# A change to a kernel

A Trainium2 kernel in raw Bass. Each change is traced through the code before it is run; then its result is given, and at the end why.

## The inputs

From the reference program:

~~~python
D_MODEL = 1024
BATCH = 1
SEQ = 256
DEPTH = 2
HEAD_DIM = 64
Q_BLOCK = 128
ROPE_THETA = 10000.0
NORM_EPS = 1e-6
A_HEADS = 8
A_KV_HEADS = 2
IDX_HEADS = 4
IDX_DIM = 64
DSA_TOPK = 256
B_HEADS = 8
B_KV_HEADS = 2
SWA_WINDOW = 128
C_HEADS = 8
C_KV_HEADS = 2
CMP_STRIDE = 16
CMP_LEN = 2 * CMP_STRIDE
CMP_HIDDEN = 128
SLC_BLOCK = 64
SLC_TOPN = 16
NSA_WINDOW = 512
D_HEADS = 8
Q_LORA = 256
KV_LORA = 128
NOPE_DIM = 64
ROPE_DIM = 32
V_DIM = 64
N_EVEN = (DEPTH + 1) // 2
N_ODD = DEPTH // 2
AB_SPLITS = (A_HEADS * HEAD_DIM, A_KV_HEADS * HEAD_DIM, A_KV_HEADS * HEAD_DIM, IDX_HEADS * IDX_DIM, IDX_DIM, IDX_HEADS, A_HEADS * HEAD_DIM, B_HEADS * HEAD_DIM, B_KV_HEADS * HEAD_DIM, B_KV_HEADS * HEAD_DIM, B_HEADS * HEAD_DIM)
AB_COLS = sum(AB_SPLITS)
AB_WIDTH = (A_HEADS + B_HEADS) * HEAD_DIM
CD_SPLITS = (C_HEADS * HEAD_DIM,) + (C_KV_HEADS * HEAD_DIM,) * 6 + (C_HEADS * 3, C_HEADS * HEAD_DIM, Q_LORA, KV_LORA, ROPE_DIM, D_HEADS * V_DIM)
DEPTH_2 = 1
N_MOD = 6
def setup_inputs(seed=0):
    out = dict(first_inputs(seed))
    for name, value in second_inputs(seed + 1).items():
        if name != "x":
            out[name + "_2"] = value
    return out
def setup_inputs(seed=0):
    import zlib
    import numpy as np
    out = dict(_drawn_inputs(seed))
    spreads = {}
    factors = {'a_qk_norm': 8.0,
     'a_kidx_norm': 3.982,
     'b_qk_norm': 8.0,
     'b_sinks': 64.0,
     'cd_norm': 4.69,
     'c_q_norm': 8.0,
     'c_k_norm': 8.0,
     'c_cmp_pe': 4.367,
     'd_q_lat_norm': 8.0,
     'd_kv_lat_norm': 7.853,
     'd_nope_norm': 8.0,
     'd_rope_norm': 8.0,
     'norm1_g_2': 40.739,
     'lambda_q1_2': 8.0,
     'lambda_k1_2': 8.0,
     'lambda_q2_2': 3.318,
     'lambda_k2_2': 8.0,
     'subln_g_2': 200.0,
     'pool_scale_2': 4.389,
     'norm2_g_2': 24.718,
     'b_router_group_2': 44.443,
     'b_router_expert_2': 48.363,
     'final_g_2': 25.505}
    for name, (base, spread) in spreads.items():
        noise = np.random.default_rng([zlib.crc32(name.encode()), seed]).standard_normal(out[name].shape)
        drawn = base * np.exp(spread * noise) if base else spread * noise
        out[name] = jnp.asarray(drawn.astype(out[name].dtype))
    for name, factor in factors.items():
        out[name] = (out[name] * factor).astype(out[name].dtype)
    return out
~~~

## The kernel

This version passes the check below. Parts that the changes do not touch are left out, as marked.

~~~python
import math
from contextlib import ExitStack
import numpy as np
import concourse.bass as bass
from concourse import mybir
P = 128
D = 1024
SEQ = 256
NT = SEQ // P
KD = D // P
HD = 64
NEG = -1.0e30
REMOVED = -3.0e38
EPS = 1e-6
TOPK_ROUNDS = min(256, SEQ // 4) // 8
N_CMP = SEQ // 16 - 1
NE = 32
FC = 4
CAP = 32
# ... lines 20 to 57 left out
SM, SM_N = offsets(SMALL_SIZES)
# ... lines 59 to 64 left out
def build(nc, x, ab_w, ab_out_w, cd_w, cmp_w1, cmp_w2, uq_w, ukv_w, cd_out_w, ada_w, ada_b, in_w, pool_mt, pool_w,
          router_w, out_w, norm_rows, gate_w, up_w, down_w, consts, smalls, out):
    F32, BF16, U8 = mybir.dt.float32, mybir.dt.bfloat16, mybir.dt.uint8
    ALU, ACT, AX = mybir.AluOpType, mybir.ActivationFunctionType, mybir.AxisListType
    ctx = ExitStack()
    with ctx:
# ... lines 71 to 88 left out
        def upto(name, n):
            return sem(name), before_stage.get(name, 0) + n
        def sem(name):
            name = stage_of.get(name, name)
            if name not in made:
                made[name] = ctx.enter_context(nc.semaphore("s_" + name))
            return made[name]
        ring = [sb(f"ring{i}", [P, SLOT]) for i in range(SLOTS)]
        X = sb("X", [P, NT, D])
        hT = sb("hT", [P, KD, SEQ])
        Y = sb("Y", [P, NT, AB_N])
        MOD = sb("MOD", [P, 6, D])
# ... lines 101 to 104 left out
        SMB = sb("SMB", [P, SM_N])
# ... lines 106 to 108 left out
        st = sb("st", [P, 64])
        st2 = sb("st2", [P, 64])
        rs = sb("rs", [P, 64])
        mhalf = sb("mhalf", [P, 64])
        mx = sb("mx", [P, 24 * 4])
# ... lines 114 to 125 left out
        rt = sb("rt", [P, NT, 5, 36])
        share = sb("share", [P, P])
        RW = sb("RW", [P, KD, 36])
        cs = sb("cs", [P, 2, KD])
        WT = sb("WT", [P, NT, NE])
        banks = ctx.enter_context(nc.psum_tensor("banks", [P, 8, 512], F32))
        bank = [banks[:, i, :] for i in range(8)]
        MK = sb("MK", [P, NT, NE])
        PM = sb("PM", [P, NT, NE])
        crowd = sb("crowd", [P, 1], mybir.dt.int32)
        zerob = sb("zerob", [P, 512], BF16)
        extra = sb("extra", [P, D])
        def const(name, rows=P):
            a, n = CO[name]
            return C[0:rows, a:a + n]
        def small(name, rows=P):
            a, n = SM[name]
            return SMB[0:rows, a:a + n]
        ident = const("ident")
# ... lines 145 to 162 left out
        def part(a, n, k=1):
            return qt_flat[:, a:a + n].rearrange("p (k n) -> p k n", k=k)
# ... lines 165 to 169 left out
        ones = qt_flat[:, 2688:2816]
# ... lines 171 to 173 left out
        SEL, SW, SWT = spare(0), spare(256), spare(512)
# ... lines 175 to 177 left out
        def add_cols(tag, w, total, some=None, k=KD):
# ... lines 179 to 239 left out
        hT_flat = hT[:, :, :].rearrange("p k n -> p (k n)")
# ... lines 241 to 298 left out
        def _(sp):
            def load_x(t):
                sp.dma_start(X[:, t, :], x[t * P:(t + 1) * P, :]).then_inc(sem(f"ld_x{t}"), 16)
            load_x(0)
            sp.dma_start(C[:, 0:P], consts[:, 0:P]).then_inc(sem("ld_id"), 16)
            sp.dma_start(SMB[:, 0:KD], smalls[:, 0:KD]).then_inc(sem("ld_col"), 16)
            load_x(1)
            for i, (name, parts, _) in enumerate(chunks):
                if name == "abin1":
                    sp.dma_start(C[:, P:CO_N], consts[:, P:CO_N]).then_inc(sem("ld_c"), 16)
                    sp.dma_start(SMB[:, KD:SM_N], smalls[:, KD:SM_N]).then_inc(sem("ld_s"), 16)
                if i >= SLOTS:
                    s, n = chunks[i - SLOTS][2]
                    sp.wait_ge(*upto(s, n))
                for off, n, k, src in parts:
                    dst = ring[i % SLOTS][:, off:off + n].rearrange("p (k n) -> p k n", k=k)
                    sp.dma_start(dst, src).then_inc(sem(f"slot{i % SLOTS}"), 16)
                if name == "abin5":
                    sp.dma_start(mod_flat[:, 0:3584], ada_b[:, 0:3584]).then_inc(sem("ld_b"), 16)
                    sp.dma_start(RW[:, :, :], router_w.rearrange("(p k) n -> p k n", k=KD)).then_inc(sem("ld_r"), 16)
                if name == "cdout1":
                    sp.wait_ge(*upto("dq_T", 8))
                    sp.dma_start(mod_flat[:, 3584:5120], ada_b[:, 3584:5120]).then_inc(sem("ld_b"), 16)
                if name == "win0":
                    sp.wait_ge(*upto("pv", U0[3]))
                    sp.dma_start(mod_flat[:, 5120:6144], ada_b[:, 5120:6144]).then_inc(sem("ld_b"), 16)
            srcs = [lambda e: gate_w[bass.ds(e, 1), :, :].rearrange("e (p k) f -> p (e k) f", k=KD),
                    lambda e: up_w[bass.ds(e, 1), :, :].rearrange("e (p k) f -> p (e k) f", k=KD),
                    lambda e: down_w[bass.ds(e, 1), :, :].rearrange("e (p c) n -> p (e c) n", c=FC)]
            def load_expert(j, e):
# ... lines 329 to 334 stand in the diff
                    sp.wait_ge(*upto("pv", U0[4]))
                    gate2 = gate_w[2:3, :, :].rearrange("e (p k) f -> p (e k) f", k=KD)
# ... lines 337 to 342 stand in the diff
            sp.wait_ge(*upto("moe_xn", NT))
            sp.dma_start(mod_flat[:, D:5 * D].rearrange("p (k n) -> p k n", k=KD), srcs[1](2)).then_inc(sem("ahead1"), 16)
            def load_pairs(slot_free):
# ... lines 346 to 351 left out
                with sp.Fori(2, NE // 2 - 1) as i:
# ... lines 353 to 358 left out
                for j in (2, 3, 4, 5):
                    slot_free(j, NE - 4 + j // 3)
                    load_expert(j, NE - 2 + j // 3)
            def load_gathered(j, e, freed_by):
                sp.wait_ge(*upto("g_down" if j % 3 == 2 else "g_gu", freed_by + 1))
                load_expert(j, e)
            def dense_free(j, e):
                if j % 3 < 2:
                    sp.wait_ge(*upto("gu_mm", e * FC + FC))
                else:
                    sp.wait_ge(*upto("down_mm", e + 1))
# ... lines 370 to 383 stand in the diff
                load_gathered(5, 3, 1)
                for j in (3, 4, 5):
                    load_gathered(j, 5, 1 if j == 3 else 3)
                for e in range(6, NE - 2):
                    for j in range(3):
                        load_gathered(3 * (e % 2) + j, e, e - 2)
                for e in (NE - 2, NE - 1):
                    for j in range(2):
                        load_gathered(3 * (e % 2) + j, e, e - 2)
                load_gathered(2, NE - 2, NE - 4)
                sp.wait_ge(*upto("g_down", NE - 2))
                down = srcs[2](NE - 1)
                for half in range(2):
                    sp.dma_start(ring[eslot(5)][:, 2048 * half:2048 * half + 2048].rearrange("p (k n) -> p k n", k=2),
# ... lines 398 to 400 left out
            for t in range(NT):
                for c in range(2):
                    sp.wait_ge(*upto("out", 2 * t + c + 1))
                    sp.dma_start(out[t * P:(t + 1) * P, 512 * c:512 * c + 512], X[:, t, 512 * c:512 * c + 512])\
                      .then_inc(sem("st"), 16)
            sp.wait_ge(*upto("st", 32 * NT))
# ... lines 407 to 413 left out
        def _(pool):
            pool.memset(mhalf[:, :], -0.5).then_inc(sem("half"), 1)
            pool.wait_ge(*upto("half", 1))
            for n, (name, a, k) in enumerate(ROOTS):
                r = N_CMP if name == "kc" else P
                pool.wait_ge(*upto("ms", n + 1))
                pool.tensor_tensor(rs[0:r, a:a + k], st2[0:r, a:a + k], mhalf[0:r, a:a + k], ALU.pow)\
                    .then_inc(sem("root"), 1)
                if name == "dh1":
                    for t in range(NT):
# ... lines 424 to 426 left out
                        pool.tensor_tensor(q3, q3, small("gain_dq").unsqueeze(1).to_broadcast([P, 8, 96]), ALU.mult)\
                            .then_inc(sem("l_gain"), 1)
                        pool.tensor_tensor(k3[:, :, 0:64], k3[:, :, 0:64],
                                           small("gain_dk").unsqueeze(1).to_broadcast([P, 8, 64]), ALU.mult)\
                            .then_inc(sem("l_gain"), 1)
        @block.scalar
# ... lines 433 to 438 stand in the diff
                if col is None:
                    act.activation(hT[:, 0:4, ts], bank[4 + 2 * t][:, :].rearrange("p (k n) -> p k n", k=4), ACT.Copy)\
                       .then_inc(sem(tag + "_Ta"), 1)
                    return
                a = SM[col][0]
                for k in range(4):
                    ins = act.activation(hT[:, k, ts], bank[4 + 2 * t][:, k * P:(k + 1) * P], ACT.Copy,
                                         scale=SMB[:, a + k:a + k + 1])
                ins.then_inc(sem(tag + "_Ta"), 1)
            def evac_cols(tag, total, own=None):
                for c in range(-(-total // 512)):
                    n = min(512, total - 512 * c)
# ... lines 451 to 459 left out
            def squares_of_x(name, t):
                sumsq(X[:, t, :], st[:, t:t + 1], name + "_ss", Y[:, t, D:2 * D])
            exps = [0]
            def exp_unit(u):
# ... lines 464 to 468 left out
                scale = 96 ** -0.5 if kind == "D" else 0.125
                for h in range(4):
                    act.activation(PB[:, u % 2, h * K:(h + 1) * K], score_of(u, h), ACT.Exp,
                                   bias=nmx[:, 4 * u + h:4 * u + h + 1], scale=scale,
                                   accum_out=sm[:, 4 * u + h:4 * u + h + 1]).then_inc(sem("exp"), 1)
                if kind == "B":
                    act.activation(sk[:, 4 * u:4 * u + 4], sk[:, 4 * u:4 * u + 4], ACT.Exp).then_inc(sem("sinkexp"), 1)
            def evac_PT(u):
# ... lines 477 to 481 left out
                act.activation(PTB[:, u % 2, 0:nb, :], banks[:, b:b + nb, :], ACT.Copy).then_inc(sem("ptA"), 1)
# ... lines 483 to 499 left out
            act.activation(cs[:, 1, :], small("c_col"), ACT.Silu).then_inc(sem("c_e"), 1)
# ... lines 501 to 506 left out
            def query_squares(c, t, squares):
                act.wait_ge(*upto("abin_mm", 2 * c + t + 1))
                act.activation(squares, bank[t][:, :], ACT.Square).then_inc(sem("ab_sq"), 1)
                take_ab(c, t)
            for t in range(NT):
                act.wait_ge(*upto("abin_mm", t + 1))
                act.activation(scrA[:, 512 + 64 * t:576 + 64 * t], bank[t][:, AB["ki"]:AB["ki"] + 64], ACT.Square,
                               accum_out=st[:, 32 * t:32 * t + 1])
# ... lines 515 to 517 left out
            for t in range(NT):
                act.wait_ge(*upto("abin_mm", t + 3))
                act.activation(scrA[:, 256 + P * t:384 + P * t], bank[t][:, 0:128], ACT.Square).then_inc(sem("ab_sq"), 1)
# ... lines 521 to 523 left out
            act.activation(QT[:, 10:12, :], bank[4][:, :], ACT.Copy).then_inc(sem("abi_Ta"), 1)
            act.wait_ge(*upto("abi_T", 2))
            act.activation(QT[:, 12, :], bank[5][:, 0:256], ACT.Copy).then_inc(sem("abi_Ta"), 1)
# ... lines 527 to 531 left out
            act.wait_ge(*upto("ms", ROOT["abk1"]))
# ... lines 533 to 535 left out
            act.activation(QT[:, 8:10, :], bank[4][:, :], ACT.Copy).then_inc(sem("abB_Ta"), 1)
            for i in range(2):
                act.wait_ge(*upto("abB_T", 2 + i))
                act.activation(QT[:, 4 + 2 * i:6 + 2 * i, :], bank[5 + i][:, :], ACT.Copy).then_inc(sem("abB_Ta"), 1)
# ... lines 540 to 542 left out
            for i in range(2):
                act.wait_ge(*upto("abA_T", 1 + i))
                act.activation(QT[:, 2 * i:2 * i + 2, :], bank[2 + i][:, :], ACT.Copy).then_inc(sem("abA_Ta"), 1)
# ... lines 546 to 572 left out
            act.activation(tmp[:, 0:128], bank[5][:, 0:128], ACT.Copy).then_inc(sem("cmp_c"), 1)
            def take_queries(t):
                act.wait_ge(*upto("cdin_mm", 4 + t + 1))
                act.activation(scrA[:, 1024 + 512 * t:1536 + 512 * t], bank[t][:, :], ACT.Square).then_inc(sem("qc_sq"), 1)
# ... lines 577 to 584 left out
            for half in range(2):
                act.wait_ge(*upto("ukv_mm", half + 1))
                b3 = bank[2 + half][:, :].rearrange("p (h d) -> p h d", h=4)
                act.activation(Dk[:, 0, :].rearrange("p (h d) -> p h d", h=8)[:, 4 * half:4 * half + 4, 0:64],
                               b3[:, :, 0:64], ACT.Copy).then_inc(sem("d_a"), 1)
                act.activation(Dv[:, 0, 256 * half:256 * half + 256].rearrange("p (h d) -> p h d", h=4),
                               b3[:, :, 64:128], ACT.Copy).then_inc(sem("d_a"), 1)
            act.wait_ge(*upto("kc_raw", 1))
            act.activation(kcv[0:N_CMP, 2, :], kcv[0:N_CMP, 0, :], ACT.Square).then_inc(sem("kc_sq"), 1)
            act.wait_ge(*upto("uq_mm", 1))
            act.activation(Dq[0][:, 0:512], bank[7][:, :], ACT.Copy).then_inc(sem("d_a"), 1)
            act.wait_ge(*upto("uq_mm", 2))
            for t in range(NT):
                act.activation(Dq[t][:, 512:768], bank[2][:, 256 * t:256 * t + 256], ACT.Copy).then_inc(sem("d_a"), 1)
            def square_latents(t):
                act.activation(Dsq[:, t, 0:768], Dq[t], ACT.Square).then_inc(sem("d_sq"), 1)
# ... lines 601 to 610 left out
            act.activation(QT[:, 4:6, :], bank[4][:, :], ACT.Copy).then_inc(sem("cdc_Ta"), 1)
            act.wait_ge(*upto("cdc_T", 3))
            act.activation(QT[:, 2:4, :], bank[7][:, :], ACT.Copy).then_inc(sem("cdc_Ta"), 1)
# ... lines 614 to 623 left out
            def turned_compressed():
                for t in range(NT):
                    act.wait_ge(*upto("c_T", t + 1))
                    act.activation(scrB[:, P * t:P * t + P], bank[4 + t][:, 0:P], ACT.Copy).then_inc(sem("c_Ta"), 1)
# ... lines 628 to 643 left out
            act.activation(lam[:, 2:4], lam[:, 0:2], ACT.Exp).then_inc(sem("lam_e"), 1)
            for t in range(NT):
                act.wait_ge(*upto("cdout_x", 3 + t))
                squares_of_x("e1", t)
                turned_rows("e1x", t)
            for c in evac_cols("win", 2048):
                pass
            for j in range(0, 4, 2):
                act.wait_ge(*upto("eq_T", j + 1))
                act.activation(QT[:, 2 * j:2 * j + 2, :], bank[4 + j % 4][:, :], ACT.Copy).then_inc(sem("eq_Ta"), 1)
            def heads_squared(t):
                act.wait_ge(*upto("post", U0[3] + 2 * t + 2))
                act.activation(Y[:, t, 2048:2560], Y[:, t, 0:512], ACT.Square)\
                   .then_inc(sem("esub_sq"), 1)
            attention(3, lambda u: heads_squared(0) if u == U0[3] + 2 else None)
# ... lines 659 to 673 stand in the diff
                    if c == 0 and not first:
                        act.wait_ge(*upto("hid", e * FC))
                    act.activation(sig[:, c, :], bank[c][:, 0:SEQ], ACT.Silu).then_inc(sem("hid_e"), 1)
            def take_tokens(q, half):
                act.wait_ge(*upto("g_x", 2 * q + half + 3))
                act.wait_ge(*upto("g_gu", 4 * q))
                act.activation(XG[:, 4 * half:4 * half + 4, :],
                               bank[3 * half][:, :].rearrange("p (k n) -> p k n", k=4), ACT.Copy).then_inc(sem("g_xc"), 1)
# ... lines 682 to 686 left out
            def take_hidden(e):
# ... lines 688 to 690 left out
                act.activation(HG, hidden_psum(e // 4)[:, 0:128], ACT.Copy).then_inc(sem("g_hc"), 1)
            act.wait_ge(*upto("g_x", 1))
            act.activation(GX[:, 0:512], bank[0][:, :], ACT.Copy).then_inc(sem("g_rowa"), 1)
            act.wait_ge(*upto("g_x", 3))
# ... lines 695 to 716 left out
        def _(v):
            count = {}
            def go(ins, name):
                ins.then_inc(sem(name), 1)
                count[name] = count.get(name, 0) + 1
            def link(ins, name="dve"):
                go(ins, name)
                v.wait_ge(*upto(name, count[name]))
            roots = [0]
            def means(k, scale, rws=P, a=0, eps=EPS):
                go(v.tensor_scalar(st2[0:rws, a:a + k], st[0:rws, a:a + k], scale, eps, ALU.mult, ALU.add), "ms")
            def rooted():
                roots[0] += 1
                v.wait_ge(*upto("root", roots[0]))
# ... lines 731 to 733 left out
            def turned_rows(tag, t, col=None):
                v.wait_ge(*upto(tag + "_T", 2 * t + 2))
                dst = hT[:, 4:8, t * P:(t + 1) * P]
                src = bank[5 + 2 * t][:, :].rearrange("p (k n) -> p k n", k=4)
                if col is None:
                    go(v.tensor_copy(dst, src), tag + "_Tv")
                else:
                    a = SM[col][0]
                    go(v.tensor_tensor(dst, src, bc_dim(SMB[:, a + 4:a + 8], 4, P), ALU.mult), tag + "_Tv")
# ... lines 743 to 756 left out
            def add_x(tag, j, gate=None, scale=None):
                c, t = j // 2, j % 2
                cols = slice(512 * c, 512 * c + 512)
                v.wait_ge(*upto(tag + "_mm", j + 1))
                src = bank[j % 4][:, :]
                if gate is not None:
                    link(v.tensor_tensor(tmp[:, :], src, MOD[:, gate, cols], ALU.mult))
                    src = tmp[:, :]
                link(v.tensor_tensor(X[:, t, cols], X[:, t, cols], src, ALU.add), tag + "_x")
                if scale is not None:
                    link(v.tensor_tensor(Y[:, t, cols], X[:, t, cols], MOD[:, scale, cols], ALU.mult))
            def add_and_norm(tag, name, turned, gate=None, rows_=None, col=None, beside=lambda n: None):
                scale = None if rows_ is None else rows_[0]
                for j in range(3):
                    add_x(tag, j, gate, scale)
                    beside(j)
                scale_x(name, 0, rows_)
                beside(3)
                turned_rows(turned, 0, col)
                beside(4)
                add_x(tag, 3, gate, scale)
                beside(5)
                scale_x(name, 1, rows_)
                beside(6)
                turned_rows(turned, 1, col)
# ... lines 782 to 799 left out
            def max_unit(u):
# ... lines 801 to 804 left out
                scale = 96 ** -0.5 if kind == "D" else 0.125
# ... lines 806 to 868 left out
            def weigh(c, ks=range(KD)):
                if ks[0] == 0:
                    arrived(v, f"ada{c}")
                    if c > 1:
                        v.wait_ge(*upto("ada_s", c - 1))
# ... lines 874 to 882 left out
            def ada(c):
                v.wait_ge(*upto("ada_s", c + 1))
# ... lines 885 to 1060 left out
                go(v.tensor_scalar(m0[:, 3:7], s0[:, 3:7], 1.0 / HD, EPS, ALU.mult, ALU.add), "ms")
# ... lines 1062 to 1233 left out
            for t in range(NT):
                v.wait_ge(*upto("pool_y", t + 1))
                go(v.tensor_tensor(Y[:, t, 512:1024], bank[6 + t][:, :], small("pool_scale"), ALU.mult), "pool_yv")
            attention(3, last_during, expert_rows)
# ... lines 1238 to 1288 stand in the diff
                with v.Fori(0, NE) as e:
                    for c in range(FC):
                        v.wait_ge(*upto("hid_e", e * FC + (c + 1)))
                        v.tensor_tensor(hid[:, c, :], sig[:, c, :], bank[c][:, SEQ:2 * SEQ], ALU.mult).then_inc(sem("hid"), 1)
                    v.wait_ge(*upto("down_mm", e + 1))
                    for j in range(4):
                        t, c = j // 2, j % 2
                        a = yacc[t][:, 512 * c:512 * c + 512]
                        v.scalar_tensor_tensor(out=a, in0=bank[4 + j][:, :], scalar=WT[:, t, bass.ds(e, 1)], in1=a,
                                               op0=ALU.mult, op1=ALU.add).then_inc(sem("acc"), 1)
                v.wait_ge(*upto("acc", 4 * NE))
            def quad(a, q):
                return a[:, :, 4 * q:4 * q + 4].unsqueeze(3).to_broadcast([P, NT, 4, CAP])
# ... lines 1302 to 1314 stand in the diff
            def hidden(e):
                v.wait_ge(*upto("g_sig", e + 1))
                if e > 0:
                    v.wait_ge(*upto("g_ht", e))
                v.tensor_tensor(HID, SIG, bank[1][64:128, 0:256], ALU.mult).then_inc(sem("g_hid"), 1)
            def outputs(e):
# ... lines 1321 to 1324 left out
                for c in range(4):
                    ins = v.tensor_tensor(YE[CAP * s:CAP * s + CAP, 256 * c:256 * c + 256], bank[2][CAP * c:CAP * c + CAP, 0:256],
                                          MOD[CAP * s:CAP * s + CAP, 5, 256 * c:256 * c + 256], ALU.mult)
                ins.then_inc(sem("g_ye"), 1)
            def turned(q):
                v.wait_ge(*upto("g_swt", q + 1))
# ... lines 1331 to 1349 stand in the diff
                for e in range(NE):
                    q = e // 4
                    if e < NE - 1:
                        hidden(e)
                    if e == NE - 2:
                        hidden(NE - 1)
                    if e % 4 == 0:
                        turned(q)
                        if q + 1 < QUADS:
                            select(q + 1)
                            spread(q + 1)
                    outputs(e)
                for t in range(NT):
                    o = slice(2 * t, 2 * t + 1)
                    v.wait_ge(*upto("sum_ss", 2 * t + 2))
                    go(v.tensor_scalar(st2[:, t:t + 1], st[:, o], st[:, 2 * t + 1:2 * t + 2], D * EPS, ALU.add, ALU.add), "ms")
                    rooted()
                    for c in range(2):
                        cols = slice(512 * c, 512 * c + 512)
                        v.scalar_tensor_tensor(out=X[:, t, cols], in0=bank[4 + 2 * t + c][:, :], scalar=rs[:, t:t + 1],
                                               in1=MOD[:, 0, cols], op0=ALU.mult, op1=ALU.mult).then_inc(sem("out"), 1)
# ... lines 1371 to 1386 left out
        def _(pe):
# ... lines 1388 to 1406 left out
            def rows_copied(tag, t):
                pe.wait_ge(*upto(tag + "_Ta", t + 1))
                pe.wait_ge(*upto(tag + "_Tv", t + 1))
# ... lines 1410 to 1427 left out
            def normed_rows(name, tag, chunk=None):
                def ready(t):
                    pe.wait_ge(*upto(name + "_xn", t + 1))
                    if t == 1 and chunk is not None:
                        pe.wait_ge(*upto("ada_v", chunk + 1))
                    turn_rows(tag, 0, t)
                    rows_copied(tag, t)
                return ready
# ... lines 1436 to 1522 left out
            def ada_sum(c):
# ... lines 1524 to 1526 left out
                pe.matmul(ada_bank(c)[:, :], share[:, :], ada_acc(c), start=True, stop=True).then_inc(sem("ada_s"), 1)
# ... lines 1528 to 1632 left out
            pe.matmul(bank[6][:, 0:64], tmp[:, 0:128], const("fold"), start=True, stop=True).then_inc(sem("cmp_t"), 1)
# ... lines 1634 to 1686 left out
            def compressed():
                pe.wait_ge(*upto("vc_own", 1))
                for t in range(NT):
                    pe.wait_ge(*upto("c_exp", t + 1))
                    pe.transpose(bank[4 + t][:, 0:P], tmp[:, P * t:P * t + P], ident).then_inc(sem("c_T"), 1)
# ... lines 1692 to 1746 left out
            def third_outputs(t):
                if t == 1:
                    pe.wait_ge(*upto("ada_v", 12))
                pe.wait_ge(*upto("esub", t + 1))
# ... lines 1751 to 1768 stand in the diff
                expert_landed(pe, e, s, i, 1)
                for c in range(FC):
                    if not first:
                        pe.wait_ge(*upto("hid", e * FC + (c - 3)))
                    for w, a in ((wg, 0), (wu, SEQ)):
                        for k in range(KD):
                            ins = pe.matmul(bank[c][:, a:a + SEQ], w(k)[:, c:512:FC], hT[:, k, :],
# ... lines 1776 to 1780 left out
                for c in range(FC):
                    pe.wait_ge(*upto("hid", e * FC + (c + 1)))
                    for j in range(4):
                        ins = pe.matmul(bank[4 + j][:, :], hid[:, c, (j // 2) * P:(j // 2 + 1) * P],
# ... lines 1785 to 1800 stand in the diff
                    for t in range(NT):
                        ins = pe.matmul(bank[3 * half][:, P * k:P * k + P], Y[:, t, 4 * half + k:D:KD], SEL[:, t, :],
                                        start=(t == 0), stop=(t == NT - 1))
                ins.then_inc(sem("g_x"), 1)
# ... lines 1805 to 1859 left out
            def turn_spread(q):
                pe.wait_ge(*upto("g_sw", q + 1))
                pe.wait_ge(*upto("g_xc", q * 2 + 1))
                for t in range(NT):
                    ins = pe.transpose(bank[0][:, P * t:P * t + P], SW[:, t, :], ident)
                ins.then_inc(sem("g_swt"), 1)
            def add_outputs(q, last=False):
                pe.wait_ge(*upto("g_swc", q + 1))
                pe.wait_ge(*upto("g_ye", q * 4 + 4))
                for j in range(4):
                    ins = pe.matmul(bank[4 + j][:, :], SWT[:, j // 2, :], YE[:, 512 * (j % 2):512 * (j % 2) + 512],
                                    start=False, stop=last)
                    if last:
# ... lines 1873 to 1885 stand in the diff
                    for k in range(4):
                        ins = pe.transpose(bank[3 * half][:, P * k:P * k + P], GX[:, 4 * half + k:D:KD], ident)
                    ins.then_inc(sem("g_x"), 1)
            def four_experts(q):
                for s in range(4):
# ... lines 1891 to 1897 left out
                        gather(q + 1, s - 1)
                    turn_hidden(q, s)
# ... lines 1900 to 1906 stand in the diff
                four_experts(0)
                with pe.Fori(1, QUADS - 1) as q:
                    four_experts(q)
# ... lines 1910 to 2008 left out
~~~

## The check

Each version is built for the chip and then run in the instruction-level simulator with its race detector on. The run must end, and the outputs must be finite and agree with the reference within bounds. A version can fail by a data race, a semaphore race, a deadlock, NaN or inf, wrong values, a read of memory that it has not written, or a refusal by the build. The simulator fills memory that was never written with NaN and refuses most reads of bytes that still belong to an earlier tile. The race detector takes semaphore waits and drains, with what follows from them, as order. Queue order serves between TensorE's matmuls and transposes, except in the row-tile case below; on another engine it does not order a compute instruction's write after an earlier compute instruction's read, whatever the distance. It also counts as data races, when nothing orders them, two engines on one PSUM bank and 32-partition quadrant, reads included; two matmuls from different row tiles of one tiling mode into one bank and quadrant; and two Pool instructions in which different Q7 cores both read or both write the same 16 partitions, the cores being counted from each operand's start partition. A wait on an engine's compute instruction covers its earlier compute instructions. Most reads of SBUF or PSUM bytes last written under another tensor's name are refused, padding included.

## Change 1, to the kernel above

~~~diff
--- before.py
+++ after.py
@@ -329,6 +329,7 @@
                 k = KD if j % 3 < 2 else FC
                 sp.dma_start(ring[eslot(j)][:, :].rearrange("p (k n) -> p k n", k=k), srcs[j % 3](e))\
                   .then_inc(sem(f"slot{eslot(j)}"), 16)
+            gate3, down2 = srcs[0](3), srcs[2](2)
             for j in range(6):
                 if j == 4:
                     sp.wait_ge(*upto("pT", U0[4]))
@@ -337,6 +338,12 @@
                     for half, dst in enumerate((scrA, scrB)):
                         sp.dma_start(dst.rearrange("p (k n) -> p k n", k=4), gate2[:, 4 * half:4 * half + 4, :])\
                           .then_inc(sem("ahead0"), 16)
+                    sp.dma_start(Y[:, :, D:2 * D].rearrange("p t (k n) -> p t k n", k=2),
+                                 gate3[:, 4:8, :].rearrange("p (t k) n -> p t k n", t=2)).then_inc(sem("ahead3"), 16)
+                    sp.wait_ge(*upto("ada_s", 12))
+                    sp.dma_start(extra[:, :].unsqueeze(1), down2[:, 3:4, :]).then_inc(sem("ahead2"), 16)
+                    sp.wait_ge(*upto("esub", 2))
+                    sp.dma_start(SMB[:, KD:KD + D].unsqueeze(1), down2[:, 2:3, :]).then_inc(sem("ahead2"), 16)
                 s, n = chunks[NFRONT - SLOTS + j][2]
                 sp.wait_ge(*upto(s, n))
                 load_expert(j, j // 3)
@@ -370,14 +377,9 @@
             sp.wait_ge(*upto("flag", 1))
             crowded = sp.value_load(crowd[0:1, 0:1], min_val=0, max_val=1)
             with sp.If(crowded == 0):
-                gate3, down2 = srcs[0](3), srcs[2](2)
+                sp.dma_start(hT_flat.rearrange("p (k n) -> p k n", k=4), gate3[:, 0:4, :]).then_inc(sem("ahead3"), 16)
                 sp.wait_ge(*upto("x_in", 2))
                 sp.dma_start(X[:, :, :], down2[:, 0:2, :]).then_inc(sem("ahead2"), 16)
-                sp.dma_start(SMB[:, KD:KD + D].unsqueeze(1), down2[:, 2:3, :]).then_inc(sem("ahead2"), 16)
-                sp.dma_start(extra[:, :].unsqueeze(1), down2[:, 3:4, :]).then_inc(sem("ahead2"), 16)
-                sp.dma_start(hT_flat.rearrange("p (k n) -> p k n", k=4), gate3[:, 0:4, :]).then_inc(sem("ahead3"), 16)
-                sp.dma_start(Y[:, :, D:2 * D].rearrange("p t (k n) -> p t k n", k=2),
-                             gate3[:, 4:8, :].rearrange("p (t k) n -> p t k n", t=2)).then_inc(sem("ahead3"), 16)
                 for j in range(3):
                     load_gathered(j, 4, 0)
                 load_gathered(4, 3, 1)
@@ -433,6 +435,16 @@
         def _(act):
             def sumsq(src, dst, name, scratch):
                 act.activation(scratch, src, ACT.Square, accum_out=dst).then_inc(sem(name), 1)
+            def turned_last(t, half):
+                act.wait_ge(*upto("mx_T", 2 * t + half + 1))
+                act.activation(hT[:, 4 * half:4 * half + 4, t * P:(t + 1) * P],
+                               bank[6 * t + half][:, :].rearrange("p (k n) -> p k n", k=4), ACT.Copy)\
+                   .then_inc(sem("mx_Tv" if half else "mx_Ta"), 1)
+            def last_squares(t, c):
+                n = 2 * t + c
+                act.wait_ge(*upto("wout_x", 2 * c + t + 1))
+                act.activation(part((1024, 1536, 2816, 3328)[n], 512)[:, 0, :], X[:, t, 512 * c:512 * c + 512], ACT.Square, scale=1.0 / 32,
+                               accum_out=st[:, n:n + 1]).then_inc(sem("moe_ss"), 1)
             def turned_rows(tag, t, col=None):
                 act.wait_ge(*upto(tag + "_T", 2 * t + 1))
                 ts = slice(t * P, (t + 1) * P)
@@ -659,15 +671,18 @@
             turned_rows("em", 0)
             heads_squared(1)
             turned_rows("em", 1)
-            for t in range(NT):
-                act.wait_ge(*upto("wout_x", 3 + t))
-                squares_of_x("moe", t)
-                turned_rows("mx", t)
-            act.wait_ge(*upto("r_g", 1))
-            for t in range(NT):
-                act.activation(rt[:, t, 1, 0:4], rt[:, t, 1, 0:4], ACT.Exp, accum_out=rt[:, t, 4, 0:1]).then_inc(sem("r_ge"), 1)
-            act.wait_ge(*upto("r_e", 1))
-            act.activation(rt[:, :, 2, 0:8], rt[:, :, 2, 0:8], ACT.Exp).then_inc(sem("r_ee"), 1)
+            last_squares(0, 0)
+            last_squares(1, 0)
+            last_squares(0, 1)
+            turned_last(0, 0)
+            last_squares(1, 1)
+            turned_last(1, 0)
+            turned_last(1, 1)
+            act.wait_ge(*upto("r_n", 1))
+            for t in range(NT):
+                act.activation(rt[:, t, 3, 16:20], rt[:, t, 1, 0:4], ACT.Exp, bias=rt[:, t, 4, 8:9],
+                               accum_out=rt[:, t, 4, 0:1]).then_inc(sem("r_e"), 1)
+                act.activation(rt[:, t, 2, 0:32], rt[:, t, 0, 4:36], ACT.Exp, bias=rt[:, t, 4, 9:10]).then_inc(sem("r_e"), 1)
             def silu_gates(e, first=False):
                 for c in range(FC):
                     act.wait_ge(*upto("gu_mm", e * FC + (c + 1)))
@@ -1238,51 +1253,63 @@
             turned_rows("em", 0)
             heads_normed(1)
             turned_rows("em", 1)
-            add_and_norm("wout", "moe", "mx", gate=2, rows_=(4, 3))
-            rank = const("rank")
             go(v.memset(ones, 1.0), "ones")
             go(v.memset(zerob[:, :], 0.0), "ones")
-            def each(ap, n):
-                return ap.unsqueeze(2).to_broadcast([P, NT, n])
-            def first_best(vals, n, hot, sc):
-                link(v.tensor_reduce(st[:, 0:2], vals, AX.X, ALU.max))
-                link(v.tensor_tensor(sc, vals, each(st[:, 0:2], n), ALU.is_equal))
-                link(v.tensor_tensor(sc, sc, rank[:, 0:n].unsqueeze(1).to_broadcast([P, NT, n]), ALU.mult))
-                link(v.tensor_reduce(st[:, 2:4], sc, AX.X, ALU.max))
-                link(v.tensor_tensor(hot, sc, each(st[:, 2:4], n), ALU.is_equal))
-            for t in range(NT):
+            go(v.memset(rt[:, :, 1, 4:8], REMOVED), "dve")
+            link(v.memset(rt[:, :, 1, 8:24], -REMOVED))
+            def last_norm(t):
+                v.wait_ge(*upto("moe_ss", 3 + t))
+                go(v.tensor_scalar(st2[:, t:t + 1], st[:, 2 * t:2 * t + 1], st[:, 2 * t + 1:2 * t + 2], EPS, ALU.add, ALU.add), "ms")
+                rooted()
+                go(v.scalar_tensor_tensor(out=Y[:, t, 0:D], in0=Y[:, t, 0:D], scalar=rs[:, t:t + 1],
+                                          in1=MOD[:, 3, :], op0=ALU.mult, op1=ALU.add), "moe_xn")
+            def choose_experts(t):
+                groups, logits, mark = rt[:, t, 1, 0:4], rt[:, t, 0, 4:36], rt[:, t, 2, 0:32]
+                best_group, best_two, top = rt[:, t, 1, 8:16], rt[:, t, 1, 16:24], rt[:, t, 1, 24:32]
+                by_group = logits.rearrange("p (g e) -> p g e", g=4)
                 v.wait_ge(*upto("route_mm", t + 1))
-                link(v.tensor_tensor(rt[:, t, 0, :], bank[t][:, 0:36], small("b_router"), ALU.add))
-            lg, ghot = rt[:, :, 0, :], rt[:, :, 3, 0:4]
-            first_best(lg[:, :, 0:4], 4, ghot, rt[:, :, 4, 4:8])
-            link(v.tensor_tensor(rt[:, :, 1, 0:4], lg[:, :, 0:4], each(st[:, 0:2], 4), ALU.subtract), "r_g")
-            el, masked = rt[:, :, 2, 0:8], rt[:, :, 0, 4:36].rearrange("p t (g e) -> p t g e", g=4)
-            link(v.tensor_tensor(masked, masked, ghot.unsqueeze(3).to_broadcast([P, NT, 4, 8]), ALU.mult))
-            link(v.tensor_reduce(el, masked.rearrange("p t g e -> p t e g"), AX.X, ALU.add))
-            hot1, hot2 = rt[:, :, 3, 8:16], rt[:, :, 3, 16:24]
-            first_best(el, 8, hot1, rt[:, :, 4, 8:16])
-            link(v.scalar_tensor_tensor(out=rt[:, :, 4, 16:24], in0=hot1, scalar=REMOVED, in1=el, op0=ALU.mult, op1=ALU.add))
-            link(v.tensor_tensor(el, el, each(st[:, 0:2], 8), ALU.subtract), "r_e")
-            first_best(rt[:, :, 4, 16:24], 8, hot2, rt[:, :, 4, 24:32])
-            def by_group(out, vals):
-                return v.tensor_tensor(out[:, :, :].rearrange("p t (g e) -> p t g e", g=4),
-                                       vals.unsqueeze(2).to_broadcast([P, NT, 4, 8]),
-                                       ghot.unsqueeze(3).to_broadcast([P, NT, 4, 8]), ALU.mult)
-            link(v.tensor_tensor(hot1, hot1, hot2, ALU.add))
-            go(by_group(MK, hot1), "mk")
-            v.wait_ge(*upto("r_ge", 2))
-            v.wait_ge(*upto("r_ee", 1))
-            link(v.tensor_tensor(hot2, hot1, el, ALU.mult))
-            link(v.tensor_reduce(st[:, 4:6], hot2, AX.X, ALU.add))
-            link(v.tensor_tensor(st[:, 4:6], st[:, 4:6], rt[:, :, 4, 0], ALU.mult))
-            link(v.reciprocal(st[:, 6:8], st[:, 4:6]))
-            link(v.tensor_tensor(hot2, hot2, each(st[:, 6:8], 8), ALU.mult))
-            link(by_group(WT, hot2))
+                go(v.tensor_tensor(logits, bank[2 + t][:, 4:36], small("b_router")[:, 4:36], ALU.add), "dve")
+                link(v.tensor_tensor(groups, bank[2 + t][:, 0:4], small("b_router")[:, 0:4], ALU.add))
+                link(v.tensor_reduce(best_group[:, 0:1], groups, AX.X, ALU.max))
+                link(v.match_replace(rt[:, t, 3, 0:8], best_group, rt[:, t, 1, 0:8], REMOVED))
+                link(v.tensor_scalar(rt[:, t, 3, 8:12], rt[:, t, 3, 0:4], 0.5 * REMOVED, NEG, ALU.is_gt, ALU.mult))
+                link(v.tensor_tensor(by_group, by_group, rt[:, t, 3, 8:12].unsqueeze(2).to_broadcast([P, 4, 8]), ALU.add))
+                link(v.max(top, logits))
+                link(v.tensor_copy(best_two[:, 0:2], top[:, 0:2]))
+                link(v.match_replace(mark, best_two, logits, REMOVED))
+                link(v.tensor_scalar(MK[:, t, :], mark, 0.5 * REMOVED, None, ALU.is_lt), "mk")
+                link(v.tensor_scalar(PM[:, t, :], MK[:, t, :], 1.0e6, -1.0e6, ALU.mult, ALU.add))
+            def place(t):
+                v.wait_ge(*upto("place", t + 1))
+                link(v.tensor_tensor(PM[:, t, :], PM[:, t, :], bank[2][:, NE * t:NE * t + NE], ALU.add))
+                v.tensor_tensor(SEL[:, t, :].rearrange("p (s n) -> p s n", s=4),
+                                const("iota").unsqueeze(1).to_broadcast([P, 4, CAP]),
+                                PM[:, t, 0:4].unsqueeze(2).to_broadcast([P, 4, CAP]), ALU.is_equal).then_inc(sem("g_sel"), 1)
+            def weights_of_experts():
+                v.wait_ge(*upto("r_e", 4))
+                total, inverse = rt[:, :, 4, 10:11], rt[:, :, 4, 11:12]
+                link(v.tensor_tensor(WT[:, :, :], rt[:, :, 2, 0:32], MK[:, :, :], ALU.mult))
+                link(v.tensor_reduce(rt[:, :, 4, 10], WT[:, :, :], AX.X, ALU.add))
+                link(v.tensor_tensor(total, total, rt[:, :, 4, 0:1], ALU.mult))
+                link(v.reciprocal(inverse, total))
+                link(v.tensor_tensor(WT[:, :, :], WT[:, :, :], inverse.to_broadcast([P, NT, NE]), ALU.mult))
+            for j in range(3):
+                add_x("wout", j, 2, 4)
+            last_norm(0)
+            add_x("wout", 3, 2, 4)
+            v.wait_ge(*upto("mx_T", 2))
+            go(v.tensor_copy(hT[:, 4:8, 0:P], bank[1][:, :].rearrange("p (k n) -> p k n", k=4)), "mx_Tv")
+            last_norm(1)
+            choose_experts(0)
+            place(0)
+            choose_experts(1)
+            place(1)
             iota = const("iota")
             def add_experts(t):
                 v.wait_ge(*upto("gated", 2 * t + 2))
                 v.tensor_tensor(X[:, t, :], X[:, t, :], yacc[t], ALU.add).then_inc(sem("res"), 1)
             def dense_experts():
+                v.wait_ge(*upto("ahead3", 16))
                 for t in range(NT):
                     v.memset(yacc[t], 0.0).then_inc(sem("yz"), 1)
                 v.wait_ge(*upto("yz", NT))
@@ -1302,13 +1329,12 @@
             def by_expert(a):
                 return a.rearrange("p t (s n) -> p t s n", s=4)
             def select(q):
-                if q > 0:
-                    v.wait_ge(*upto("g_x", 2 * q + 2))
-                    v.wait_ge(*upto("g_sw", q))
+                v.wait_ge(*upto("g_x", 2 * q + 2))
+                v.wait_ge(*upto("g_sw", q))
                 v.tensor_tensor(by_expert(SEL), iota.unsqueeze(1).unsqueeze(1).to_broadcast([P, NT, 4, CAP]), quad(PM, q),
                                 ALU.is_equal).then_inc(sem("g_sel"), 1)
             def spread(q):
-                v.wait_ge(*upto("g_sel", q + 1))
+                v.wait_ge(*upto("g_sel", q + 2))
                 if q > 0:
                     v.wait_ge(*upto("g_swt", q))
                 v.tensor_tensor(by_expert(SW), by_expert(SEL), quad(WT, q), ALU.mult).then_inc(sem("g_sw"), 1)
@@ -1331,19 +1357,15 @@
                 if q > 0:
                     v.wait_ge(*upto("g_add", q))
                 v.tensor_copy(SWT, bank[0][:, 0:256].rearrange("p (t n) -> p t n", t=NT)).then_inc(sem("g_swc"), 1)
-            v.wait_ge(*upto("mk", 1))
-            v.wait_ge(*upto("place", 3))
-            link(v.scalar_tensor_tensor(out=PM[:, :, :], in0=bank[2][:, 0:2 * NE].rearrange("p (t e) -> p t e", t=NT),
-                                        scalar=1.0, in1=MK[:, :, :], op0=ALU.add, op1=ALU.mult))
-            link(v.tensor_scalar(PM[:, :, :], PM[:, :, :], -1.0, None, ALU.add))
-            select(0)
-            spread(0)
             link(v.tensor_reduce(st[:, 0:1], bank[2][:, 2 * NE:3 * NE], AX.X, ALU.max))
             go(v.tensor_scalar(crowd[:, :], st[:, 0:1], CAP + 0.5, None, ALU.is_gt), "flag")
+            go(v.tensor_scalar(rt[:, :, 4, 8:10], rt[:, :, 1, 8:25:16], -1.0, None, ALU.mult), "r_n")
             v.wait_ge(*upto("g_x", 2))
             go(v.tensor_copy(GX[:, 512:1024], bank[1][:, :]), "g_rows")
+            weights_of_experts()
             v.wait_ge(*upto("g_x", 4))
             go(v.tensor_copy(XG[:, 4:8, :], bank[3][:, :].rearrange("p (k n) -> p k n", k=4)), "g_xv")
+            spread(0)
             v.wait_ge(*upto("flag", 1))
             crowded = v.value_load(crowd[0:1, 0:1], min_val=0, max_val=1)
             with v.If(crowded == 0):
@@ -1751,18 +1773,27 @@
                 turn_rows("em", 0, t)
                 rows_copied("em", t)
             project("wout", D, third_outputs)
-            rows_ready = normed_rows("moe", "mx")
-            for t in range(NT):
-                rows_ready(t)
+            def turn_last(t):
+                pe.wait_ge(*upto("moe_xn", t + 1))
+                for half in range(2):
+                    for k in range(4):
+                        ins = pe.transpose(bank[6 * t + half][:, k * P:(k + 1) * P], Y[:, t, 4 * half + k:D:KD], ident)
+                    ins.then_inc(sem("mx_T"), 1)
+            def keep_residual(t, c):
+                pe.wait_ge(*upto("wout_x", 3 + t))
+                return pe.matmul(bank[4 + 2 * t + c][:, :], ident, X[:, t, 512 * c:512 * c + 512], start=True, stop=False)
+            def route(t):
+                rows_copied("mx", t)
                 pe.wait_ge(*upto("ld_r", 16))
                 for k in range(KD):
-                    ins = pe.matmul(bank[t][:, 0:36], hT[:, k, t * P:(t + 1) * P], RW[:, k, :],
+                    ins = pe.matmul(bank[2 + t][:, 0:36], hT[:, k, t * P:(t + 1) * P], RW[:, k, :],
                                     start=(k == 0), stop=(k == KD - 1))
                 ins.then_inc(sem("route_mm"), 1)
-                pe.wait_ge(*upto("wout_x", 3 + t))
-                for c in range(2):
-                    ins = pe.matmul(bank[4 + 2 * t + c][:, :], ident, X[:, t, 512 * c:512 * c + 512], start=True, stop=False)
-                ins.then_inc(sem("x_in"), 1)
+            turn_last(0)
+            keep_residual(0, 0)
+            keep_residual(0, 1).then_inc(sem("x_in"), 1)
+            route(0)
+            turn_last(1)
             def expert(e, s, i, first):
                 wg, wu, wd = [expert_weight(e, s, j) for j in range(3)]
                 expert_landed(pe, e, s, i, 0)
@@ -1785,16 +1816,20 @@
                                         wd(c)[:, 512 * (j % 2):512 * (j % 2) + 512],
                                         start=(c == 0), stop=(c == FC - 1))
                 ins.then_inc(sem("down_mm"), 1)
-            pe.wait_ge(*upto("ones", 2))
-            pe.wait_ge(*upto("mk", 1))
             before = const("before")
-            pe.matmul(bank[2][:, 0:NE], before, MK[:, 0, :], start=True, stop=True).then_inc(sem("place"), 1)
-            pe.matmul(bank[2][:, NE:2 * NE], before, MK[:, 1, :], start=True, stop=False)
-            pe.matmul(bank[2][:, NE:2 * NE], ones, MK[:, 0, :], start=False, stop=True).then_inc(sem("place"), 1)
-            pe.matmul(bank[2][:, 2 * NE:3 * NE], ones, MK[:, 0, :], start=True, stop=False)
-            pe.matmul(bank[2][:, 2 * NE:3 * NE], ones, MK[:, 1, :], start=False, stop=True).then_inc(sem("place"), 1)
+            def place_first():
+                pe.wait_ge(*upto("mk", 1))
+                pe.matmul(bank[2][:, 0:NE], before, MK[:, 0, :], start=True, stop=True).then_inc(sem("place"), 1)
+            def count_first():
+                pe.wait_ge(*upto("ones", 2))
+                pe.matmul(bank[2][:, NE:2 * NE], ones, MK[:, 0, :], start=False, stop=False)
+                pe.matmul(bank[2][:, 2 * NE:3 * NE], ones, MK[:, 0, :], start=False, stop=False)
+            def place_second():
+                pe.wait_ge(*upto("mk", 2))
+                pe.matmul(bank[2][:, NE:2 * NE], before, MK[:, 1, :], start=False, stop=True)
+                pe.matmul(bank[2][:, 2 * NE:3 * NE], ones, MK[:, 1, :], start=False, stop=True).then_inc(sem("place"), 1)
             def gather(q, half):
-                pe.wait_ge(*upto("g_sel", q + 1))
+                pe.wait_ge(*upto("g_sel", q + 2))
                 if half == 0:
                     pe.wait_ge(*upto("g_swc", q))
                 for k in range(4):
@@ -1873,13 +1908,14 @@
                         ins.then_inc(sem("sums"), 1)
                 if not last:
                     ins.then_inc(sem("g_add"), 1)
-            def gather_rows():
-                pe.wait_ge(*upto("g_sel", 1))
+            def gather_rows(t):
+                pe.wait_ge(*upto("g_sel", t + 1))
                 for half in range(2):
-                    for t in range(NT):
-                        ins = pe.matmul(bank[half][:, :], SEL[:, t, :], Y[:, t, 512 * half:512 * half + 512],
-                                        start=(t == 0), stop=(t == NT - 1))
-                    ins.then_inc(sem("g_x"), 1)
+                    ins = pe.matmul(bank[half][:, :], SEL[:, t, :], Y[:, t, 512 * half:512 * half + 512],
+                                    start=(t == 0), stop=(t == NT - 1))
+                    if t == NT - 1:
+                        ins.then_inc(sem("g_x"), 1)
+            def turn_gathered():
                 pe.wait_ge(*upto("g_rowa", 1))
                 pe.wait_ge(*upto("g_rows", 1))
                 for half in range(2):
@@ -1900,7 +1936,15 @@
                     if last_quad(q) and s == 2:
                         gate_up(q, 3)
                     down(q, s)
-            gather_rows()
+            place_first()
+            route(1)
+            count_first()
+            gather_rows(0)
+            place_second()
+            gather_rows(1)
+            keep_residual(1, 0)
+            turn_gathered()
+            keep_residual(1, 1).then_inc(sem("x_in"), 1)
             pe.wait_ge(*upto("flag", 1))
             crowded = pe.value_load(crowd[0:1, 0:1], min_val=0, max_val=1)
             with pe.If(crowded == 0):
~~~

### Trace

1. Hunks, in order.
- SP: `gate3, down2` hoisted; three ahead loads (Y cols D:2D, `extra`, SMB cols KD:KD+D) move before the flag. The hT and X loads stay under the If.
- ACT: `turned_last` (banks 0, 1, 6, 7 into hT, `mx_Ta`/`mx_Tv`) and `last_squares` (`moe_ss`, st 0..3, scratch in qt_flat); softmax exps wait on `r_n` and raise `r_e`.
- DVE: `last_norm`, `choose_experts`, `place`, `weights_of_experts`; `select` and `spread` counts shift by one; crowd, `r_n` and `spread(0)` rearranged.
- PE: `turn_last`, `keep_residual`, `route` (bank 2+t), `place_first`/`count_first`/`place_second` (bank 2), `gather_rows(t)` and `turn_gathered`, in a new order.

2. SP loads. Y cols 1024:2048 are written after `pT` U0[4]. The square scratch for the last norm has left that range: `last_squares` writes `part((1024, 1536, 2816, 3328)[n], 512)`. `heads_squared` uses Y cols 2048:2560 and 0:512, the pool output 512:1024. No printed overlap. SMB cols KD:KD+1024 are now overwritten after `esub` 2, before `small("b_router")` is read in `choose_experts`. The offsets in SM are left out, so whether `b_router` lies in that range cannot be said.

3. `extra` waits `ada_s` 12; its other users are left out. The hT load sits after `flag`: `flag` follows `place` 2, which follows route(1) on the PE, so hT's last reads are covered on the gathered path. The X load waits `x_in` 2, raised by `keep_residual(1, 1)`, the last PE read of X.

4. `moe_ss`: ACT order is (0,0)=1, (1,0)=2, (0,1)=3, then (1,1)=4. `last_norm(0)` waits 3 and `last_norm(1)` waits 4, so both halves of each t are in. Scale 1/32 squared is 1/1024, giving the mean; EPS is added after. Values agree.

5. Could the first trips deadlock? ACT `turned_last(0, 0)` sits before `last_squares(1, 1)` and needs `mx_T` 1, thus `moe_xn` 1, thus `moe_ss` 3, already raised. `last_squares(1, 1)` needs `wout_x` 4, from `add_x` 3 on DVE, which follows `last_norm(0)`. DVE then waits `mx_T` 2, whose PE transposes need only `moe_xn` 1. No cycle.

6. `mx_Tv` has two producers: the DVE copy (t=0, half 1) and ACT `turned_last(1, 1)`. Can ACT's increment meet route(0)'s wait for 1? ACT needs `mx_T` 4, raised by `turn_last(1)`, which the PE issues after route(0) and its waits. Only the DVE increment can serve. Closed.

7. Banks up to route. wout uses banks 0..3. `turn_last(0)` writes 0 and 1 after `moe_xn` 1, after DVE read j=0,1,2. route(0) writes bank 2 cols 0:36 after j=2 was read. route(1) writes bank 3, whose j=3 read precedes `moe_xn` 2. `keep_residual(0, c)` writes banks 4 and 5; `third_outputs` includes `rows_copied("em", t)`, so those were evacuated. `turn_last(1)` uses 6 and 7.

8. Bank 2 with `place_first`. `choose_experts(0)` reads bank 2 cols 0:36 (logits, then groups under `link`), and raises `mk` 1 much later. `place_first` waits `mk` 1, so that read precedes the write. Its start=True clears the bank's bits, so `count_first` with start=False overwrites cols 32:96 rather than adding stale data; the PSUM page of the Trainium skill states that rule. Values are right.

9. Next, bank 2 after `place_first`. PE order: `place_first()`, `route(1)`, `count_first()`, `gather_rows(0)`, `place_second()`. On DVE, `place(0)` does `v.wait_ge(*upto("place", 1))` then `v.tensor_tensor(PM..., bank[2][:, 0:32], ALU.add)`. Question: what holds `count_first` until that read is done?
- `count_first` waits only `ones` 2, met by the two memsets long before.
- route(1) ahead of it waits `mx_Ta` 2, `mx_Tv` 2 and `ld_r` 16. Those are ACT copies of banks 6 and 7 after `mx_T` 3 and 4, plus the DVE copy that precedes `choose_experts(0)`. None depends on `place(0)`.
- The first PE wait on `place(0)` is `g_sel` 1 in `gather_rows(0)`, which comes after `count_first`.

10. So `place(0)` reads bank 2, all 128 partitions, after `place_first`'s completion, while the PE may write bank 2 cols 32:96 on the same partitions. Disjoint columns do not help: the Trainium skill's PSUM page says a TensorE write beside a VectorE read in one bank and quadrant collides whatever the address. The check counts two engines on one bank and quadrant without order. Both `matmul` calls of `count_first` are in this position. In time too it is near: `moe_xn` 2 precedes `choose_experts(0)` on DVE, so route(1)'s copies are likely done by then, leaving only eight small matmuls before `count_first`.

11. `place_second` follows `g_sel` 1, so `place(0)` has ended by then; `place(1)` waits `place` 2, the last bank 2 write of this stage. That part is ordered. `mk` 2 follows `choose_experts(1)`, which reads bank 3 after route(1).

12. Rest. `gather_rows` writes banks 0 and 1, evacuated under route(0)'s `rows_copied`. `g_x` counts: two at gather_rows(1), two at `turn_gathered`, matching waits 1, 2, 3, 4. `g_sel` is raised twice before quad 1, matching `q + 2`. `rt[:, :, 1, 8:25:16]` picks cols 8 and 24, the group maximum and top logit. `r_e` counts four. `ahead3` 16 in the dense branch covers the Y load, the only one there.

13. Weighing: the unordered bank 2 pair in step 9 exists on every schedule, as no wait chain joins them. The `b_router` placement in step 2 stays undecided. The forecast is a data race: PE `count_first` writing bank 2 against the DVE read in `place(0)`.

Verdict before the run: it fails with a data race (chance of passing: 5 in 100).

### Result

The version failed with a data race.

~~~text
PsumBankConflict: PSUM bank conflict (core 0): DVE READ(banks) and the earlier PE WRITE(banks) both use PSUM bank 2, partitions 0-31, and nothing orders them: the earlier instruction is PE instruction #1149 and engine DVE is only synchronized with PE instructions through #1140.
Prior Instruction I-4552 :  PE Matmult wait:S[s_ones]>=2 out=[dt.float32@banks_set+1056:[[4096, 128], [1, 32]]] in=[dt.float32@MK_set:[[64, 128], [1, 32]], dt.float32@QT_set+2688:[[4096, 128], [1, 128]]] start_tensor_calc=False stop_tensor_calc=False tile_size=(128, 128) tile_position=(0, 0) 
Current Instruction I-2624 : DVE TensorTensor wait:S[s_place]>=1 out=[dt.float32@PM_set:[[64, 128], [1, 32]]] in=[dt.float32@PM_set:[[64, 128], [1, 32]], dt.float32@banks_set+1024:[[4096, 128], [1, 32]]] op=AluOpType.add  update:S[s_dve]++1
~~~

## Trying a fix

Steps 9 and 10 found it: PE #1149 (I-4552) is `count_first`'s first matmul into bank 2; DVE I-2624 is the read in `place(0)`, synchronized only through PE #1140. The write needs `g_sel` 1 before it, which `gather_rows(0)` already awaits, so `count_first` belongs behind that call.

~~~diff
--- before.py
+++ after.py
@@ -1939,6 +1939,6 @@
             place_first()
             route(1)
+            gather_rows(0)
             count_first()
-            gather_rows(0)
             place_second()
             gather_rows(1)
~~~

`g_sel` 1 is raised after the linked bank 2 read in `place(0)`, so both matmuls of `count_first` now follow that read. `gather_rows(0)` touches only banks 0 and 1, and needs `place` 1 alone, so no cycle or count changes; `place(1)` still awaits `place` 2. The written-bits stay clear for columns 32:96. The remaining risk is a hidden fault on left-out lines, above all the offset of `b_router` in SMB. Chance of passing: 85 in 100.

The patched version stopped with an error in the simulator.

~~~text
RuntimeError: I-4555: start=False matmul into banks outside an open accumulation group in that PSUM bank (none started, already stopped, or the data belongs to another group): missing start=True?
~~~

### A second try, on top of the first

The first fault is gone and another that it hid now shows. The patch put `count_first` behind `gather_rows(0)`, and I-4555 is likely its first matmul: two gather matmuls and a wait now stand ahead of it. It writes bank 2 with start=False, yet `place_first` had already closed its group with stop=True, so none is open in the bank. Making both `count_first` matmuls start=True would be wrong: the second start clears the bank's written-bits, and `place_second` would then overwrite columns 32:64 instead of adding. One repair is to open each group and close it before the next starts. So `count_first` opens only columns NE:2 * NE; `place_second` closes them, then opens and closes 2 * NE:3 * NE. No other printed new matmul with start=False lacks its start.

~~~diff
--- before.py
+++ after.py
@@ -1823,9 +1823,9 @@
             def count_first():
                 pe.wait_ge(*upto("ones", 2))
-                pe.matmul(bank[2][:, NE:2 * NE], ones, MK[:, 0, :], start=False, stop=False)
-                pe.matmul(bank[2][:, 2 * NE:3 * NE], ones, MK[:, 0, :], start=False, stop=False)
+                pe.matmul(bank[2][:, NE:2 * NE], ones, MK[:, 0, :], start=True, stop=False)
             def place_second():
                 pe.wait_ge(*upto("mk", 2))
                 pe.matmul(bank[2][:, NE:2 * NE], before, MK[:, 1, :], start=False, stop=True)
+                pe.matmul(bank[2][:, 2 * NE:3 * NE], ones, MK[:, 0, :], start=True, stop=False)
                 pe.matmul(bank[2][:, 2 * NE:3 * NE], ones, MK[:, 1, :], start=False, stop=True).then_inc(sem("place"), 1)
             def gather(q, half):
~~~

Bank 2 now holds one open group at a time, as in the passing kernel. The start in `count_first` clears bits but no data, and columns 0:32 have been read by `place(0)` before it. The start for columns 64:96 comes after columns 32:64 are complete. `place` still reaches 2 on the last matmul, so no count moves. The risk left is a further hidden fault, in values or in left-out lines such as the offset of `b_router`. Chance of passing: 84 in 100.

The patched version passed the check.

The check confirms both repairs: the bank 2 pair is ordered and each group is opened. The patched version was not run on a chip. The first try cures the race; the second meets the simulator's rule on open groups and, by the page's rule for the bits, leaves the sums as they were. Together they keep most of the change. It gives up overlap: `count_first` now follows `place(0)`, and the matmul of `ones` and `MK[:, 0, :]` into columns 64:96 waits for `mk` 2. A wait for `g_sel` 1 in `count_first` would give the same order.

## Why change 1 failed

The deciding rule, in the check's text and the Trainium skill's PSUM page, is per bank and quadrant, so disjoint columns do not help. The old kernel's DVE waited `place` 3, after every bank 2 matmul of that stage, and its next bank 2 matmuls were ordered behind that read.

The second rule is the simulator's, as its message puts it: a matmul with start=False, written as these are, needs an open accumulation group in its bank. `place_first` closes its own with stop=True. The old kernel opened columns 32:64 and columns 64:96 each with a start=True, and closed the first group before it opened the second. The change dropped both starts. On a chip the bits that `place_first` left clear would make the first writes overwrite, as step 8 says, so this refusal does not by itself show wrong values there.

A run of the failing version on a chip could be harmed by the race: the page gives error 1004 when such accesses overlap, and says that colliding readers mostly get wrong data. How often they would was not tested.

The trace in hindsight. Steps 9 and 10 decided it. Two details of step 1 are false. It gives `turned_last` "banks 0, 1, 6, 7", but the calls are (0, 0), (1, 0) and (1, 1), so ACT reads banks 0, 6 and 7; DVE copies bank 1, as step 6 had it. It also says that the counts of `select` shift by one, but `select` keeps its counts and loses only its `if q > 0`; the `g_sel` counts in `spread` and `gather` do shift by one. Step 8's clearing rule holds, but the step stopped at the values: it saw `start=False` after a closed group and did not ask whether the simulator accepts it, which the first try's run answered. Step 2 left `b_router`'s place in SMB open, since SM's sizes are left out, and step 3 left `extra`'s users open. The tries touched neither load, and the patched version's pass settles both for the check.

To carry over. When a stage's matmuls into one PSUM bank are split so that a reader waits for only the first, check that every later matmul into that bank and a quadrant that the reader reads is ordered after the reader, whatever columns it writes, and that each start=False matmul written as these are still finds an open accumulation group in its bank, as the simulator demands.
